# A change to a kernel

A Trainium2 kernel in Tile. Each change is traced through the code before it is run; then its result is given, and at the end why.

## The inputs

From the reference program:

~~~python
D_MODEL = 1024
BATCH = 1
SEQ = 512
DEPTH = 2
N_EVEN = (DEPTH + 1) // 2
N_ODD = DEPTH // 2
D_A = D_MODEL // 2
D_B = D_MODEL // 2
CONV_A = 31
CONV_B = 3
D_IN_EVEN = 2 * D_A + 3 * D_B
D_RNN = D_MODEL
RNN_BLOCK = 256
RNN_HEADS = D_RNN // RNN_BLOCK
CONV_C = 4
LRU_C = 8.0
N_EXPERTS = 16
N_EXPERT_GROUPS = 4
EXPERTS_PER_GROUP = N_EXPERTS // N_EXPERT_GROUPS
TOP_K = 2
D_EXPERT = D_MODEL
MOE_BLOCK = 128
LN_EPS = 1e-5
ALPHA = (2.0 * DEPTH) ** 0.25
BETA = (8.0 * DEPTH) ** -0.25
kernel_name = "hybrid_conformer_shortconv_rglru_grouped_moe_deepnorm"
_drawn_inputs = setup_inputs
def setup_inputs(seed: int = 0) -> dict:
    key = jax.random.key(seed)
    ks = jax.random.split(key, 26)
    nrm = lambda k, shape, s: jax.random.normal(k, shape, jnp.float32) * s
    a0 = jax.random.uniform(ks[19], (N_ODD, D_RNN), jnp.float32, 0.9, 0.999)
    s0 = a0 ** (1.0 / LRU_C)
    lam = jnp.log(s0) - jnp.log1p(-s0)
    return {
        "x": nrm(ks[0], (BATCH, SEQ, D_MODEL), 1.0),
        "ln1_g": 1.0 + nrm(ks[1], (DEPTH, D_MODEL), 0.02),
        "ln1_b": nrm(ks[2], (DEPTH, D_MODEL), 0.02),
        "ln2_g": 1.0 + nrm(ks[3], (DEPTH, D_MODEL), 0.02),
        "ln2_b": nrm(ks[4], (DEPTH, D_MODEL), 0.02),
        "even_w_in": nrm(ks[5], (N_EVEN, D_MODEL, D_IN_EVEN), D_MODEL ** -0.5),
        "even_a_dw": nrm(ks[6], (N_EVEN, CONV_A, D_A), CONV_A ** -0.5),
        "even_a_dw_b": nrm(ks[7], (N_EVEN, D_A), 0.02),
        "even_a_ln_g": 1.0 + nrm(ks[8], (N_EVEN, D_A), 0.02),
        "even_a_ln_b": nrm(ks[9], (N_EVEN, D_A), 0.02),
        "even_b_dw": nrm(ks[10], (N_EVEN, CONV_B, D_B), CONV_B ** -0.5),
        "even_w_out": nrm(ks[11], (N_EVEN, D_A + D_B, D_MODEL), BETA * (D_A + D_B) ** -0.5),
        "odd_w_in": nrm(ks[12], (N_ODD, D_MODEL, 2 * D_RNN), D_MODEL ** -0.5),
        "odd_c_dw": nrm(ks[13], (N_ODD, CONV_C, D_RNN), CONV_C ** -0.5),
        "odd_c_dw_b": nrm(ks[14], (N_ODD, D_RNN), 0.02),
        "odd_w_gate_a": nrm(ks[15], (N_ODD, RNN_HEADS, RNN_BLOCK, RNN_BLOCK), RNN_BLOCK ** -0.5),
        "odd_b_gate_a": nrm(ks[16], (N_ODD, RNN_HEADS, RNN_BLOCK), 0.02),
        "odd_w_gate_x": nrm(ks[17], (N_ODD, RNN_HEADS, RNN_BLOCK, RNN_BLOCK), RNN_BLOCK ** -0.5),
        "odd_b_gate_x": nrm(ks[18], (N_ODD, RNN_HEADS, RNN_BLOCK), 0.02),
        "odd_lam": lam,
        "odd_w_out": nrm(ks[20], (N_ODD, D_RNN, D_MODEL), BETA * D_RNN ** -0.5),
        "w_router": nrm(ks[21], (D_MODEL, N_EXPERTS), D_MODEL ** -0.5),
        "b_router": nrm(ks[22], (N_EXPERTS,), 0.01),
        "moe_w1": nrm(ks[23], (DEPTH, N_EXPERTS, D_MODEL, D_EXPERT), D_MODEL ** -0.5),
        "moe_w3": nrm(ks[24], (DEPTH, N_EXPERTS, D_MODEL, D_EXPERT), D_MODEL ** -0.5),
        "moe_w2": nrm(ks[25], (DEPTH, N_EXPERTS, D_EXPERT, D_MODEL), BETA * D_EXPERT ** -0.5),
    }
def setup_inputs(seed=0):
    import zlib
    import numpy as np
    out = dict(_drawn_inputs(seed))
    spreads = {}
    factors = {'even_a_ln_g': 3.03, 'even_a_ln_b': 4.335, 'odd_b_gate_a': 32.962, 'odd_b_gate_x': 8.0}
    for name, (base, spread) in spreads.items():
        noise = np.random.default_rng([zlib.crc32(name.encode()), seed]).standard_normal(out[name].shape)
        drawn = base * np.exp(spread * noise) if base else spread * noise
        out[name] = __import__('jax').numpy.asarray(drawn.astype(out[name].dtype))
    for name, factor in factors.items():
        out[name] = (out[name] * factor).astype(out[name].dtype)
    return out
~~~

## The kernel

This version passes the check below. Parts that the changes do not touch are left out, as marked.

~~~python
import math
from collections import deque
from contextlib import ExitStack
import concourse.bass as bass
import concourse.tile as tile
from concourse import mybir
from concourse.bass import ds
from concourse.masks import make_identity
from concourse._compat import with_exitstack
F32 = mybir.dt.float32
F32R = mybir.dt.float32r
BF = mybir.dt.bfloat16
I32 = mybir.dt.int32
AF = mybir.ActivationFunctionType
OP = mybir.AluOpType
AX = mybir.AxisListType
P = 128
T = 512
NT = T // P
D = 1024
KD = D // P
HALF = 512
E = 16
NG = 4
EPG = E // NG
EPS = 1e-5
ALPHA = 4.0 ** 0.25
LRU_C = 8.0
NV = 39
NW = 18
def pt(ap, p=P):
    return ap.rearrange("(k p) n -> p k n", p=p)
class Stream:
    def __init__(self, k, cap):
        self.k, self.cap = k, cap
        self.queue, self.live, self.ready = deque(), deque(), deque()
        self.lead = 0
        self.lo = k.nc.vector
    def plan(self, n, src):
        self.queue.append((n, src))
    def plan_cols(self, w, c):
        self.plan(KD, pt(w)[:, :, c * P:(c + 1) * P])
    def plan_rows(self, w, k):
        self.plan(1, pt(w)[:, k:k + 1])
    def plan_expert(self, w1, w3, w2):
        for h in range(2):
            for k in range(0, KD, 2):
                for w in (w1, w3):
                    self.plan(2, pt(w)[:, k:k + 2, h * HALF:(h + 1) * HALF])
        for k in range(KD):
            self.plan_rows(w2, k)
    def pump(self, cap=None):
        while self.queue and len(self.live) < (self.cap if cap is None else cap):
            n, src = self.queue.popleft()
            raw = self.k.V([P, n, D // n], F32, "raw")
            self.k.nc.sync.dma_start(raw, src)
            self.live.append((n, raw))
    def split(self):
        if not self.live:
            self.pump(1)
        n, raw = self.live.popleft()
        wh = self.k.V([P, n, D // n], F32R, "wh")
        wl = self.k.V([P, n, D // n], F32R, "wl")
        self.k.nc.scalar.activation(wh, raw, AF.Copy)
        self.lo.tensor_tensor(wl, raw, wh.bitcast(F32), op=OP.subtract)
        self.pump()
        return wh, wl
    def get(self):
        w = self.ready.popleft() if self.ready else self.split()
        self.ahead()
        return w
    def ahead(self):
        while len(self.ready) < self.lead and (self.live or self.queue):
            self.ready.append(self.split())
class Trunk:
    def __init__(self, ctx, tc, I, out, dbg=None):
        self.tc, self.nc, self.I, self.out = tc, tc.nc, I, out
        self.dbg = dbg or {}
        self.cp = ctx.enter_context(tc.tile_pool(name="consts", bufs=1))
        self.vp = ctx.enter_context(tc.tile_pool(name="vp", bufs=NV))
        self.wp = ctx.enter_context(tc.tile_pool(name="wp", bufs=NW))
        self.sp = ctx.enter_context(tc.tile_pool(name="small", bufs=3))
        self.pp = ctx.enter_context(tc.tile_pool(name="psum", bufs=8, space=bass.MemoryType.PSUM))
        self.n = 0
        self.kept = None
        self.ws = Stream(self, 4)
    def nm(self, s):
        self.n += 1
        return f"{s}{self.n}"
    def take(self, pool, shape, dt, s, tag):
        if self.kept is None:
            return pool.tile(list(shape), dt, name=self.nm(s), tag=tag)
        key = (tag, s, tuple(shape))
        if key not in self.kept:
            self.kept[key] = pool.tile(list(shape), dt, name=self.nm(s), tag=tag)
        return self.kept[key]
    def V(self, shape, dt=F32, s="v"):
        return self.take(self.vp, shape, dt, s, "v")
    def W(self, shape, dt=F32, s="w"):
        return self.take(self.wp, shape, dt, s, "w")
    def bank(self, shape=(P, HALF), s="b"):
        return self.take(self.pp, shape, F32, s, "b")
    def C(self, shape, dt=F32, s="c"):
        n = self.nm(s)
        return self.cp.tile(shape, dt, name=n, tag=n)
    def S(self, shape, dt=F32, s="s", bufs=3):
        return self.sp.tile(shape, dt, name=self.nm(s), tag=s, bufs=bufs)
    def hilo(self, hi, lo, src):
        self.nc.scalar.activation(hi, src, AF.Copy)
        self.nc.vector.tensor_tensor(lo, src, hi.bitcast(F32), op=OP.subtract)
    def consts(self):
        nc = self.nc
# ... lines 113 to 118 left out
        self.tri = self.C([P, P], BF)
        nc.gpsimd.affine_select(out=self.tri, in_=self.ones, pattern=[[1, P]], compare_op=OP.is_gt,
                                fill=0.0, base=0, channel_multiplier=-1)
        it = self.C([P, P], F32)
        nc.gpsimd.iota(it, pattern=[[1, P]], base=0, channel_multiplier=0,
                       allow_small_or_imprecise_dtypes=True)
        self.iota = self.C([P, P], BF)
        nc.vector.tensor_copy(self.iota, it)
        ip = self.C([P, 1], F32)
        nc.gpsimd.iota(ip, pattern=[[0, 1]], base=0, channel_multiplier=1,
                       allow_small_or_imprecise_dtypes=True)
        self.dum = self.C([P, 2], F32)
# ... lines 131 to 135 left out
        for t in range(NT):
            nc.gpsimd.memset(self.aux[:, t, :, 0:1], float(t))
        nc.vector.tensor_copy(self.aux[:, :, :, 1:2].rearrange("p t e o -> p (t e o)"),
                              ip[:, 0:1].broadcast_to([P, NT * E]))
        nc.gpsimd.memset(self.aux[:, :, :, 2:3], 1.0)
        self.mhalf = self.C([P, 8], F32)
        nc.vector.memset(self.mhalf, -0.5)
        self.wr = self.C([P, KD, E], F32)
        nc.gpsimd.dma_start(self.wr, pt(self.I["w_router"]))
        self.br = self.C([P, E], F32)
        br = self.I["b_router"]
        nc.gpsimd.dma_start(self.br, bass.AP(tensor=br.tensor, offset=br.offset, ap=[[0, P], [1, E]]))
    def param_rows(self, rows, width, q):
        src = self.V([P, 1024], F32, "prow")
        self.nc.vector.memset(src[:, 0:width], 0.0)
        o = 0
        for r in rows:
            q.dma_start(src[o:o + r.shape[0], 0:width], r)
            o += r.shape[0]
        return src, width, o
    def channel_params(self, src, width, n):
        nc = self.nc
        res = self.C([P, width // P, n])
        for c0 in range(0, width // P, 4):
            ps = self.bank([P, 4, P], "pp")
            for c in range(4):
                nc.tensor.transpose(ps[:, c], src[:, (c0 + c) * P:(c0 + c + 1) * P], self.ident)
            nc.vector.tensor_copy(res[:, c0:c0 + 4, :], ps[:, :, 0:n])
        return res
    def bcast_rows(self, vec, s):
        t = self.V([P, D], F32, s)
        self.nc.scalar.dma_start(t, bass.AP(tensor=vec.tensor, offset=vec.offset, ap=[[0, P], [1, D]]))
        return t
    def stats(self, parts):
        nc = self.nc
        st = self.S([P, 2, 6], F32, "bst")
        for h, q in enumerate(parts):
            nc.vector.bn_stats(st[:, h], q)
        mv = self.S([P, 5], F32, "mv", bufs=4)
        nc.vector.bn_aggr(mv[:, 0:2], st[:, 0:len(parts)])
        nc.vector.tensor_scalar(mv[:, 2:3], mv[:, 1:2], EPS, None, op0=OP.add)
        nc.gpsimd.tensor_tensor(mv[:, 3:4], mv[:, 2:3], self.mhalf[:, 0:1], op=OP.pow)
        return mv
    def halves(self, z):
        return [z[:, h * HALF:(h + 1) * HALF] for h in range(2)]
    def layer_norm(self, o, z, g, b):
        nc = self.nc
        mv = self.stats(self.halves(z))
        nc.vector.scalar_tensor_tensor(o, z, mv[:, 0:1], g, op0=OP.subtract, op1=OP.mult)
        nc.vector.scalar_tensor_tensor(o, o, mv[:, 3:4], b, op0=OP.mult, op1=OP.add)
    def turn_half(self, xs):
        res = []
        for b in range(KD // 2):
            ps = self.bank([P, 2, 2 * P], "xp")
            for j in range(2):
                for t, x in enumerate(xs):
                    self.nc.tensor.transpose(ps[:, j, t * P:(t + 1) * P],
                                             x[:, (2 * b + j) * P:(2 * b + j + 1) * P], self.ident)
            res.append(ps)
        return res
    def scaled(self, ps, b, gb, on_act):
        nc = self.nc
        v = self.W([P, 2, 2 * P], F32, "xv")
        for j in range(2):
            g = gb[:, 2 * b + j]
            if on_act:
                nc.scalar.activation(v[:, j], ps[:, j], AF.Identity, bias=g[:, 1:2], scale=g[:, 0:1])
            else:
                nc.vector.tensor_scalar(v[:, j], ps[:, j], g[:, 0:1], g[:, 1:2], op0=OP.mult, op1=OP.add)
        return v
    def split_half(self, xT, src, b, half):
        c = slice(half * 2 * P, (half + 1) * 2 * P)
        if b not in xT:
            xT[b] = [self.V([P, 2, T], F32R, "xT") for _ in range(2)]
        hi, lo = xT[b]
        self.hilo(hi[:, :, c], lo[:, :, c], src)
    def pairs_in(self, xT):
        return [(xT[k // 2][0][:, k % 2], xT[k // 2][1][:, k % 2]) for k in range(KD)]
    def mm3(self, ps, pairs):
        nc = self.nc
        n = len(pairs)
        for i, ((ah, al), (bh, bl)) in enumerate(pairs):
            nc.tensor.matmul(ps, ah, bh, start=(i == 0), stop=False)
            nc.tensor.matmul(ps, ah, bl, start=False, stop=False)
        for i, ((ah, al), (bh, bl)) in enumerate(pairs):
            nc.tensor.matmul(ps, al, bh, start=False, stop=(i == n - 1))
    def project_in(self, xT, w):
        wh, wl = w
        ps = self.bank()
        self.mm3(ps, [((wh[:, k], wl[:, k]), xT[k]) for k in range(KD)])
        return ps
    def out_begin(self, korder):
        self.wo, self.wo_left, self.po = {}, list(korder), {}
    def out_weights(self, n):
        for _ in range(min(n, len(self.wo_left))):
            self.wo[self.wo_left.pop(0)] = self.ws.get()
    def out_part(self, t, ks, mix, first, last):
        nc = self.nc
        if first:
            self.po[t] = [self.bank(), self.bank()]
        for i, k in enumerate(ks):
            while k not in self.wo:
                self.out_weights(1)
            mh, ml = mix(k, t)
            wh, wl = self.wo[k]
            for a, w in ((mh, wh), (ml, wh), (mh, wl)):
                for h in range(2):
                    nc.tensor.matmul(self.po[t][h], a, w[:, 0, h * HALF:(h + 1) * HALF],
                                     start=(first and i == 0 and a is mh and w is wh),
                                     stop=(last and i == len(ks) - 1 and w is wl))
    def out_finish(self, t, x, g, b):
        nc = self.nc
        z = self.V([P, D], F32, "z")
        for h, ps in enumerate(self.po.pop(t)):
            sl = slice(h * HALF, (h + 1) * HALF)
            nc.vector.scalar_tensor_tensor(z[:, sl], x[:, sl], ALPHA, ps, op0=OP.mult, op1=OP.add)
        self.layer_norm(z, z, g, b)
        return z
    def plan_even(self):
        self.order0 = []
        for i in range(4):
            self.order0 += [i, 4 + i]
        for i in range(4):
            self.order0 += [12 + i, 16 + i, 8 + i]
        ks = self.korder(0)
        for idx, c in enumerate(self.order0):
            self.ws.plan_cols(self.I["even_w_in"][0], c)
            if idx >= 16:
                for _ in range(2):
                    self.ws.plan_rows(self.I["even_w_out"][0], ks.pop(0))
    def korder(self, layer):
        return list(range(KD)) if layer else [4, 5, 6, 7, 0, 1, 2, 3]
    def conv_mixer(self, xT, prm):
        nc, ws = self.nc, self.ws
        W_A, B_A, W_B = 0, 31, 34
        self.out_begin(self.korder(0))
        self.mixb, self.conv = {}, {}
        todo, active = deque(), []
        def conv_v(i, av):
            acc = self.bank(s="cv")
            nc.vector.tensor_scalar(acc, av, prm[:, i, W_A + 30:W_A + 31], prm[:, i, B_A:B_A + 1],
                                    op0=OP.mult, op1=OP.add)
            yield
            for s in range(1, 31):
                nc.vector.scalar_tensor_tensor(acc[:, s:], av[:, 0:T - s], prm[:, i, 30 - s:31 - s],
                                               acc[:, s:], op0=OP.mult, op1=OP.add)
                yield
            sb = self.W([P, T], F32, "cacc")
            nc.scalar.activation(sb, acc, AF.Copy)
            self.conv[i] = sb
        def conv_g(i, av):
            acc = self.W([P, T], F32, "cacc")
            nc.scalar.activation(acc, av, AF.Identity, bias=prm[:, i, B_A:B_A + 1],
                                 scale=prm[:, i, W_A + 30:W_A + 31])
            self.conv[i] = acc
            for s in range(1, 31):
                tmp = self.W([P, T], F32, "ctmp")
                nc.scalar.activation(tmp[:, 0:T - s], av[:, 0:T - s], AF.Copy, scale=prm[:, i, 30 - s:31 - s])
                nc.gpsimd.tensor_tensor(acc[:, s:], acc[:, s:], tmp[:, 0:T - s], op=OP.add)
                yield
        def taps(n):
            while n > 0 and (active or todo):
                while todo and len(active) < 2:
                    active.append(todo.popleft())
                g = active.pop(0)
                try:
                    next(g)
                    active.append(g)
                    n -= 1
                except StopIteration:
                    pass
        side = None
        pend = {}
        for idx, c in enumerate(self.order0):
            ws.lo = nc.vector if idx < 3 else nc.gpsimd
            if idx == 14:
                ws.cap = 6
            ps = self.project_in(xT, ws.get())
            if idx >= 16:
                self.out_weights(2)
            if c < 4:
                pend["val"] = ps
            elif c < 8:
                i = c - 4
                av = self.W([P, T], F32, "av")
                nc.scalar.activation(av, ps, AF.Sigmoid)
                nc.vector.tensor_tensor(av, av, pend.pop("val"), op=OP.mult)
                if i == 0:
                    side = conv_g(i, av)
                else:
                    todo.append(conv_v(i, av))
            elif c >= 16:
                i = c - 16
                cx = pend.pop("c")
                nc.vector.tensor_tensor(cx, cx, ps, op=OP.mult)
                y = self.W([P, T], F32, "by")
                nc.vector.tensor_scalar(y, cx, prm[:, i, W_B + 2:W_B + 3], None, op0=OP.mult)
                for s in (1, 2):
                    nc.vector.scalar_tensor_tensor(y[:, s:], cx[:, 0:T - s], prm[:, i, W_B + 2 - s:W_B + 3 - s],
                                                   y[:, s:], op0=OP.mult, op1=OP.add)
                pend["y"] = y
            elif c >= 12:
                pend["c"] = self.W([P, T], F32, "cc")
                nc.scalar.activation(pend["c"], ps, AF.Copy)
            else:
                i = c - 8
                y = pend.pop("y")
                nc.vector.tensor_tensor(y, y, ps, op=OP.mult)
                m = self.V([P, 2, T], F32R, "mixb")
                self.hilo(m[:, 0], m[:, 1], y)
                self.mixb[4 + i] = m
            taps(6)
            for _ in range(2):
                if side is not None and next(side, 0) == 0:
                    side = None
        while side is not None:
            if next(side, 0) == 0:
                side = None
        taps(10 ** 6)
    def even_out(self, prm, x_src, g, b):
        nc = self.nc
        G_A, BE_A = 32, 33
        nt, am = {}, {}
        def norm(t):
            ps = self.bank()
            for i in range(4):
                nc.tensor.transpose(ps[:, i * P:(i + 1) * P], self.conv[i][:, t * P:(t + 1) * P], self.ident)
            mv = self.stats([ps])
            nt[t] = self.W([P, HALF], F32, "nt")
            nc.vector.tensor_scalar(nt[t], ps, mv[:, 0:1], mv[:, 3:4], op0=OP.subtract, op1=OP.mult)
        def back(t):
            ps = self.bank([P, 4, P])
            for i in range(4):
                nc.tensor.transpose(ps[:, i], nt[t][:, i * P:(i + 1) * P], self.ident)
            sl = self.W([P, 4, P], F32, "sl")
            for i in range(4):
                nc.scalar.activation(sl[:, i], ps[:, i], AF.Silu,
                                     bias=prm[:, i, BE_A:BE_A + 1], scale=prm[:, i, G_A:G_A + 1])
            am[t] = self.V([P, 2, 4, P], F32R, "mixa")
            self.hilo(am[t][:, 0], am[t][:, 1], sl)
        def mix(k, t):
            if k < 4:
                return am[t][:, 0, k], am[t][:, 1, k]
            return tuple(self.mixb[k][:, j, t * P:(t + 1) * P] for j in range(2))
        A, B = [0, 1, 2, 3], [4, 5, 6, 7]
        x1 = {}
        def finish(t):
            x1[t] = self.out_finish(t, x_src(t), g, b)
        self.out_part(0, B, mix, True, False)
        self.out_part(1, B, mix, True, False)
# ... lines 386 to 393 left out
        back(2)
        finish(0)
        back(3)
        self.out_part(1, A, mix, False, True)
        finish(1)
        self.out_part(2, A, mix, False, True)
        self.router_tile(0, x1.pop(0))
        finish(2)
        self.out_part(3, B, mix, True, False)
        self.router_tile(1, x1.pop(1))
        self.out_part(3, A, mix, False, True)
        self.router_tile(2, x1.pop(2))
        finish(3)
        self.router_tile(3, x1.pop(3), True)
    def plan_odd(self):
        I, ws = self.I, self.ws
        w_in = I["odd_w_in"][0]
        for c in (8, 9):
            ws.plan_cols(w_in, c)
        for hp in range(2):
            for w in (I["odd_w_gate_a"], I["odd_w_gate_x"]):
                ws.plan(4, w[0][2 * hp:2 * hp + 2].rearrange("h (k p) n -> p (h k) n", p=P))
            for c in ((10, 11, 12) if hp == 0 else (13, 14, 15)):
                ws.plan_cols(w_in, c)
        for c in range(8):
            ws.plan_cols(w_in, c)
        for k in self.korder(1):
            ws.plan_rows(I["odd_w_out"][0], k)
    def lru_scale(self, lam):
        nc, n = self.nc, KD
        t = self.C([P, 8, n])
        nc.vector.tensor_scalar(t[:, 0], lam, -1.0, None, op0=OP.mult)
        nc.vector.tensor_tensor(t[:, 1], t[:, 0], lam, op=OP.min)
        nc.vector.memset(t[:, 2], math.e)
        nc.gpsimd.tensor_tensor(t[:, 3], t[:, 2], t[:, 1], op=OP.pow)
        nc.vector.tensor_scalar(t[:, 4], t[:, 3], 2.0, None, op0=OP.add)
        nc.vector.reciprocal(t[:, 4], t[:, 4])
        nc.vector.tensor_tensor(t[:, 4], t[:, 3], t[:, 4], op=OP.mult)
        nc.vector.tensor_tensor(t[:, 5], t[:, 4], t[:, 4], op=OP.mult)
        nc.vector.memset(t[:, 6], 1.0 / 19.0)
        for c in range(17, 0, -2):
            nc.vector.tensor_tensor(t[:, 6], t[:, 6], t[:, 5], op=OP.mult)
            nc.vector.tensor_scalar(t[:, 6], t[:, 6], 1.0 / c, None, op0=OP.add)
        nc.vector.tensor_tensor(t[:, 6], t[:, 6], t[:, 4], op=OP.mult)
        nc.vector.tensor_scalar(t[:, 7], t[:, 0], 0.0, LRU_C / 2, op0=OP.max, op1=OP.mult)
        nc.vector.scalar_tensor_tensor(t[:, 7], t[:, 6], LRU_C, t[:, 7], op0=OP.mult, op1=OP.add)
        return t[:, 7]
    def rglru_mixer(self, xT, prm, lsc):
        nc, ws, v = self.nc, self.ws, self.nc.vector
        W_C, B_C, B_GA, B_GX = 0, 4, 5, 6
        hs, self.mixo = {}, {}
        xc, xch = {}, {}
        wg = {}
        work = deque()
        def recurrence(h, tp, sq, t1):
            hv = self.V([P, 2, T], F32, "hv")
            for i in range(2):
                aa = self.W([P, T], F32, "aa")
                v.tensor_scalar(tp[i], tp[i], 1.0, None, op0=OP.add)
                v.reciprocal(tp[i], tp[i])
                yield 3.7
                v.tensor_scalar(aa, tp[i], 2.0, -1.0, op0=OP.mult, op1=OP.add)
                v.tensor_tensor(tp[i], tp[i], sq[i], op=OP.mult)
                v.tensor_tensor(t1[i], t1[i], tp[i], op=OP.mult)
                yield 1.6
                v.tensor_tensor_scan(hv[:, i], aa, t1[i], 0.0, op0=OP.mult, op1=OP.add)
                hs[2 * h + i] = hv[:, i]
                yield 1.1
        def spend(budget, until=None):
            while work and (until not in hs if until is not None else budget > 0):
                c = next(work[0], None)
                if c is None:
                    work.popleft()
                else:
                    budget -= c
        def gates(h):
            tp, sq, t1 = [], [], []
            for i in range(2):
                j = 2 * h + i
                got = []
                for w, bias in ((wg[h // 2][0], B_GA), (wg[h // 2][1], B_GX)):
                    wh, wl = w
                    c0, k0 = i * P, 2 * (h % 2)
                    ps = self.bank()
                    self.mm3(ps, [((wh[:, k0 + q, c0:c0 + P], wl[:, k0 + q, c0:c0 + P]), xch[2 * h + q])
                                  for q in range(2)])
                    s = self.W([P, T], F32, "gt")
                    nc.scalar.activation(s, ps, AF.Sigmoid, bias=prm[:, j, bias:bias + 1])
                    got.append(s)
                nc.scalar.activation(got[0], got[0], AF.Tanh, scale=lsc[:, j:j + 1])
                nc.gpsimd.tensor_tensor(got[1], got[1], xc.pop(j), op=OP.mult)
                tp.append(got[0])
                t1.append(got[1])
            for i in range(2):
                s = self.W([P, T], F32, "sq")
                nc.scalar.activation(s, tp[i], AF.Sqrt, scale=4.0)
                sq.append(s)
            work.append(recurrence(h, tp, sq, t1))
        for idx, c in enumerate(list(range(8, 16)) + list(range(8))):
            if c in (10, 13):
                wg[len(wg)] = (ws.get(), ws.get())
            ps = self.project_in(xT, ws.get())
            if c >= 8:
                j = c - 8
                x = self.W([P, T], F32, "xc")
                v.tensor_scalar(x, ps, prm[:, j, W_C + 3:W_C + 4], prm[:, j, B_C:B_C + 1],
                                op0=OP.mult, op1=OP.add)
                for s in range(1, 4):
                    v.scalar_tensor_tensor(x[:, s:], ps[:, 0:T - s], prm[:, j, W_C + 3 - s:W_C + 4 - s],
                                           x[:, s:], op0=OP.mult, op1=OP.add)
                xc[j] = x
                m = self.V([P, 2, T], F32R, "xch")
                self.hilo(m[:, 0], m[:, 1], x)
                xch[j] = (m[:, 0], m[:, 1])
                spend(4.0)
                if j >= 3 and j % 2 == 1:
                    gates(j // 2 - 1)
            else:
                if c == 0:
                    gates(3)
                    wg.clear()
                    ws.cap = 3
                    self.out_begin(self.korder(1))
                y = self.W([P, T], F32, "gy")
                nc.scalar.activation(y, ps, AF.Gelu_apprx_tanh)
                spend(0, until=c)
                v.tensor_tensor(y, y, hs[c], op=OP.mult)
                m = self.V([P, 2, T], F32R, "mixo")
                self.hilo(m[:, 0], m[:, 1], y)
                self.mixo[c] = m
                spend(3.0)
    def odd_out(self, x_src, g, b):
        def mix(k, t):
            return tuple(self.mixo[k][:, j, t * P:(t + 1) * P] for j in range(2))
        ks = self.korder(1)
        x1 = {}
        for t in range(NT):
            self.out_part(t, ks[:6], mix, True, False)
            if t:
                self.router_tile(t - 1, x1.pop(t - 1))
            self.out_part(t, ks[6:], mix, False, True)
            x1[t] = self.out_finish(t, x_src(t), g, b)
        self.router_tile(NT - 1, x1.pop(NT - 1), True)
    def router_begin(self):
        self.lg = self.bank([P, NT, E], "lg")
        self.x1d = self.tc.dram_tile([T, D], F32, name=self.nm("x1d"))
        self.acc = self.tc.dram_tile([T + P, D], F32, name=self.nm("acc"))
    def router_tile(self, t, x1, last=False):
        nc = self.nc
        nc.gpsimd.dma_start(self.x1d[t * P:(t + 1) * P], x1)
        xT = self.V([P, KD, P], F32, "x1T")
        for h in range(2):
            ps = self.bank()
            for i in range(4):
                k = 4 * h + i
                nc.tensor.transpose(ps[:, i * P:(i + 1) * P], x1[:, k * P:(k + 1) * P], self.ident)
            o = xT[:, 4 * h:4 * h + 4].rearrange("p k n -> p (k n)")
            if h and last:
                nc.vector.tensor_copy(o, ps)
            else:
                nc.scalar.activation(o, ps, AF.Copy)
        for k in range(KD):
            nc.tensor.matmul(self.lg[:, t], xT[:, k], self.wr[:, k], start=(k == 0), stop=(k == KD - 1))
        ax = self.V([P, D], F32, "ax")
        nc.scalar.activation(ax, x1, AF.Copy, scale=ALPHA)
        nc.gpsimd.dma_start(self.acc[t * P:(t + 1) * P], ax)
        if t == 0:
            nc.gpsimd.dma_start(self.acc[T:T + P], ax)
    def route(self):
        nc, v = self.nc, self.nc.vector
        G4 = NT * NG
        def s(n, w=None, dt=F32):
            nm = self.nm("rt")
            return self.sp.tile([P, NT, n] if w is None else [P, n, w], dt, name=nm, tag=f"rt{n}_{w}_{dt}",
                                bufs={E: 8, 1: 8}.get(n if w is None else 0, 3))
        def b(ap, n):
            return ap.broadcast_to([P, ap.shape[1], n])
        def first_max(x, n):
            m = s(1)
            v.tensor_reduce(m, x, axis=AX.X, op=OP.max)
            eq = s(n)
            v.tensor_tensor(eq, x, b(m, n), op=OP.is_equal)
            v.tensor_tensor(eq, eq, self.desc[:, None, 0:n].broadcast_to([P, NT, n]), op=OP.mult)
            q = s(1)
            v.tensor_reduce(q, eq, axis=AX.X, op=OP.max)
            v.tensor_tensor(eq, eq, b(q, n), op=OP.is_equal)
            return m, eq
        L = s(E)
        v.tensor_tensor(L, self.lg, self.br[:, None, :].broadcast_to([P, NT, E]), op=OP.add)
        m = s(1)
        v.tensor_reduce(m, L, axis=AX.X, op=OP.max)
        v.tensor_tensor(L, L, b(m, E), op=OP.subtract)
        th = s(E)
        nc.scalar.activation(th, L, AF.Tanh, scale=0.5)
# ... lines 588 to 608 left out
        def bg(x):
            return x.rearrange("p t g -> p (t g)")[:, :, None].broadcast_to([P, G4, EPG])
        v.tensor_tensor(pmg, pg, bg(sel), op=OP.mult)
        v.tensor_tensor(pmg, pmg, bg(off), op=OP.add)
        m1, a1 = first_max(pm, E)
        v.scalar_tensor_tensor(pm, a1, -4.0, pm, op0=OP.mult, op1=OP.add)
        m2, a2 = first_max(pm, E)
        A = s(E)
        v.tensor_tensor(A, a1, a2, op=OP.add)
        ab = s(E, None, BF)
        v.tensor_copy(ab, A)
        ps = self.bank([P, 2, NT, E], "ps")
# ... lines 621 to 625 left out
        self.pos = self.S([P, NT, E], F32, "pos", bufs=2)
# ... lines 627 to 633 left out
        v.tensor_tensor(a1, a1, b(m1, E), op=OP.mult)
        v.tensor_tensor(a2, a2, b(m2, E), op=OP.mult)
        v.tensor_tensor(a1, a1, a2, op=OP.add)
# ... lines 637 to 655 left out
    def slots(self, cols):
        nc, v = self.nc, self.nc.vector
        n = len(cols)
        ps = self.bank([P, n, 6], "sl")
        for i, (pos, aux) in enumerate(cols):
            S = self.W([P, NT, P], BF, "S")
# ... lines 662 to 677 left out
    def gather(self, slot):
        xe = self.V([P, D], F32, "xe")
        self.nc.gpsimd.indirect_dma_start(
            out=xe, out_offset=None, in_=self.x1d[:, :],
            in_offset=bass.IndirectOffsetOnAxis(ap=slot[0], axis=0))
        return xe
    def expert_in(self, xe):
        nc = self.nc
        th = self.V([P, KD, P], F32R, "xeh")
        tl = self.V([P, KD, P], F32R, "xel")
        for h in range(2):
            ps = self.bank([P, 4, P])
            for i in range(4):
                k = 4 * h + i
                nc.tensor.transpose(ps[:, i], xe[:, k * P:(k + 1) * P], self.ident)
            self.hilo(th[:, 4 * h:4 * h + 4], tl[:, 4 * h:4 * h + 4], ps)
        return th, tl
    def mm_unit(self, pss, stat, w, first, last):
        nc = self.nc
        wh, wl = w
        n = len(stat)
        for a, q, end in ((0, wh, False), (1, wh, False), (0, wl, True)):
            for i in range(n):
                for j, ps in enumerate(pss):
                    nc.tensor.matmul(ps, stat[i][a], q[:, i, j * HALF:(j + 1) * HALF],
                                     start=(first and i == 0 and a == 0 and not end),
                                     stop=(last and i == n - 1 and end))
    def expert(self, xeT, get, hook):
        nc = self.nc
        th, tl = xeT
        xs = [(th[:, k], tl[:, k]) for k in range(KD)]
        hts, hm = {}, {}
        def hidden(h, p1, p3):
            s = self.W([P, HALF], F32, f"hs{h}")
            nc.scalar.activation(s, p1, AF.Silu)
            nc.vector.tensor_tensor(s, s, p3, op=OP.mult)
            hm[h] = s
        def turn(h):
            ps = self.bank([P, 4, P])
            for i in range(4):
                nc.tensor.transpose(ps[:, i], hm[h][:, i * P:(i + 1) * P], self.ident)
            m = self.V([P, 2, 4, P], F32R, f"ht{h}")
            self.hilo(m[:, 0], m[:, 1], ps)
            for i in range(4):
                hts[4 * h + i] = (m[:, 0, i], m[:, 1, i])
# ... lines 723 to 740 left out
        return ys
    def scatter(self, ys, slot):
        nc = self.nc
        y = self.V([P, D], F32, "y")
        for h in range(2):
            nc.scalar.activation(y[:, h * HALF:(h + 1) * HALF], ys[h], AF.Identity, scale=slot[2])
        nc.gpsimd.indirect_dma_start(
            out=self.acc[:, :], out_offset=bass.IndirectOffsetOnAxis(ap=slot[1], axis=0),
            in_=y, in_offset=None, compute_op=OP.add)
    def moe(self, layer):
        nc, tc = self.nc, self.tc
        slots, nxt = {}, {}
        def fill(es):
            for e, s in zip(es, self.slots([(self.pos[:, :, e], lambda t, e=e: self.aux[:, t, e])
                                            for e in es])):
                slots[e] = s
# ... lines 757 to 761 left out
        self.ws.cap = 24
        for e in range(E):
            if e == E - 1:
                with tc.If(self.nextra > 0):
# ... lines 766 to 770 left out
                    self.kept = None
            def hook(u):
                if u == 0 and e + 1 < E:
                    nxt["xe"] = self.gather(slots[e + 1])
                if u == 4 and e % 4 == 1 and e + 3 < E:
                    fill(list(range(e + 3, e + 7)))
                if u == 13 and e + 1 < E:
                    nxt[e + 1] = self.expert_in(nxt.pop("xe"))
                if e == E - 2:
                    if u == 0:
                        self.ws.cap = 8
                    if u == 20:
                        self.place_rows(slots[E - 1][3])
                if e == E - 1:
                    if u == 2:
                        self.base_begin()
                    if 10 <= u < 14:
                        self.base_split(u - 10)
                    if u == 21:
                        self.ws.lead = 0
# ... lines 791 to 803 left out
    def place_rows(self, tok):
        nc = self.nc
        it = self.W([P, T], F32, "it")
        nc.gpsimd.iota(it, pattern=[[1, T]], base=0, channel_multiplier=0, allow_small_or_imprecise_dtypes=True)
        self.place = self.W([P, T], F32R, "place")
        nc.vector.tensor_scalar(self.place, it, tok, None, op0=OP.is_equal)
    def base_begin(self):
        nc = self.nc
        self.bz, self.bs, self.bp = [], {}, {}
        for t in range(NT):
            z = self.V([P, D], F32, "az")
            nc.gpsimd.dma_start(z, self.acc[t * P:(t + 1) * P])
            self.bz.append(z)
    def base_split(self, t):
        z = self.bz[t]
        h, l = self.V([P, D], F32R, "azh"), self.V([P, D], F32R, "azl")
        self.hilo(h, l, z)
        self.bs[t] = (h, l)
        self.bz[t] = None
    def base_mm(self, t):
        self.bp[t] = [self.bank(), self.bank()]
        for h, ps in enumerate(self.bp[t]):
            for i, q in enumerate(self.bs[t]):
                self.nc.tensor.matmul(ps, self.identr, q[:, h * HALF:(h + 1) * HALF], start=(i == 0), stop=False)
    def total(self, t):
        if t not in self.bp:
            self.base_mm(t)
        pss = self.bp.pop(t)
        for i, q in enumerate(self.yhl):
            for h, ps in enumerate(pss):
                self.nc.tensor.matmul(ps, self.place[:, t * P:(t + 1) * P], q[:, h], start=False, stop=(i == 1))
        return pss
    def extra(self, layer, it):
        nc, v, I = self.nc, self.nc.vector, self.I
# ... lines 838 to 842 left out
        v.tensor_reduce(g[:, 1:2], f[:, 0], axis=AX.X, op=OP.max)
        v.tensor_tensor(g[:, 2:3], g[:, 1:2], it, op=OP.subtract)
        v.tensor_scalar(g[:, 2:3], g[:, 2:3], float(P), -float(P + 1), op0=OP.mult, op1=OP.add)
        v.tensor_scalar(it, it, 1.0, None, op0=OP.add)
# ... lines 847 to 851 left out
        t = self.S([P, NT, E], F32, "xp", bufs=1)
        v.scalar_tensor_tensor(t, self.pos, 1.0, f[:, 1:2].broadcast_to([P, NT, E]), op0=OP.add, op1=OP.mult)
        pos = self.S([P, NT], F32, "xpos", bufs=1)
        v.tensor_reduce(pos, t, axis=AX.X, op=OP.add)
        v.tensor_scalar(pos, pos, g[:, 2:3], None, op0=OP.add)
        ax = self.W([P, NT, 6, E], F32, "xax")
        v.tensor_tensor(ax.rearrange("p t c e -> p (t c) e"),
# ... lines 859 to 862 left out
        v.tensor_copy(a6, af)
        slot, = self.slots([(pos, lambda t: a6[:, t])])
        xe = self.gather(slot)
        st = Stream(self, 1)
        st.lead = 0
        st.plan_expert(*(I[n][layer][ds(er, 1)].rearrange("o k n -> (o k) n")
                         for n in ("moe_w1", "moe_w3", "moe_w2")))
        self.scatter(self.expert(self.expert_in(xe), st.get, lambda u: None), slot)
    def auxT(self):
        t = self.W([P, NT, 6, E], F32, "xat")
        for i in range(NT):
            self.nc.vector.tensor_copy(t[:, i], self.aux[:, i].rearrange("p e c -> p c e"))
        return t.rearrange("p t c e -> p (t c) e")
@with_exitstack
def build(ctx, tc, I, out, dbg=None, stop=None):
# ... lines 878 to 880 left out
    ws = k.ws
    xt = []
    for t in range(NT):
        x = k.V([P, D], F32, "x")
        nc.sync.dma_start(x, I["x"][0][t * P:(t + 1) * P])
        xt.append(x)
    k.plan_even()
    for layer in range(2):
# ... lines 889 to 895 left out
    k.consts()
    xT = {}
    for h in range(2):
        for b, ps in enumerate(k.turn_half(xt[2 * h:2 * h + 2])):
            k.split_half(xT, ps, b, h)
    xt = None
    xT = k.pairs_in(xT)
    prm = k.channel_params(*rows0)
    rows1 = k.param_rows([I["odd_c_dw"][0], I["odd_c_dw_b"], I["odd_b_gate_a"].rearrange("o h n -> o (h n)"),
                          I["odd_b_gate_x"].rearrange("o h n -> o (h n)"), I["odd_lam"],
                          I["ln2_g"][0:1], I["ln2_b"][0:1]], 1024, nc.gpsimd)
    g1 = k.bcast_rows(I["ln1_g"][0], "g1")
    b1 = k.bcast_rows(I["ln1_b"][0], "b1")
    k.router_begin()
    ws.cap, ws.lead = 14, 2
    k.conv_mixer(xT, prm)
    xT = None
    ws.lo = nc.vector
    prm1 = k.channel_params(*rows1)
    lsc = k.lru_scale(prm1[:, :, 7])
    def x_src(t):
        x = k.V([P, D], F32, "xr")
        nc.scalar.dma_start(x, I["x"][0][t * P:(t + 1) * P])
        return x
    k.even_out(prm, x_src, g1, b1)
    g1 = b1 = None
    ws.cap = 24
    ws.pump()
    k.route()
    k.moe(0)
    x2d = tc.dram_tile([T, D], F32, name="x2d")
    xT, ns, mvs, turned = {}, [], [], []
    gb = prm1[:, :, 8:10]
    def normalise(t):
        mv, pss = mvs[t]
        nc.vector.scalar_tensor_tensor(mv[:, 4:5], mv[:, 0:1], -1.0, mv[:, 3:4], op0=OP.mult, op1=OP.mult)
        n = k.V([P, D], F32, "n2")
        for q, ps in zip(k.halves(n), pss):
            nc.scalar.activation(q, ps, AF.Identity, bias=mv[:, 4:5], scale=mv[:, 3:4])
        nc.scalar.dma_start(x2d[t * P:(t + 1) * P], n)
        ns.append(n)
    for t in range(NT + 1):
        if t < NT:
            pss = k.total(t)
            if t == 0:
                k.base_mm(NT - 1)
            mvs.append((k.stats(pss), pss))
        if t:
            normalise(t - 1)
    ws.lead, ws.lo = 2, nc.gpsimd
    ws.ahead()
    for h in range(2):
        turned.append(k.turn_half(ns[2 * h:2 * h + 2]))
    for b in range(KD // 2):
        v1 = k.scaled(turned[1][b], b, gb, False)
        k.split_half(xT, k.scaled(turned[0][b], b, gb, True), b, 0)
        k.split_half(xT, v1, b, 1)
    ns = mvs = turned = None
    xT = k.pairs_in(xT)
    g2 = k.bcast_rows(I["ln2_g"][0], "g2")
    b2 = k.bcast_rows(I["ln2_b"][0], "b2")
    g1 = k.bcast_rows(I["ln1_g"][1], "g1")
    b1 = k.bcast_rows(I["ln1_b"][1], "b1")
    k.router_begin()
    ws.lo, ws.cap = nc.gpsimd, 5
    k.rglru_mixer(xT, prm1, lsc)
    xT = None
    ws.lo = nc.vector
    def x_src(t):
        x = k.V([P, D], F32, "xr")
        nc.scalar.dma_start(x, x2d[t * P:(t + 1) * P])
        nc.gpsimd.tensor_tensor(x, x, g2, op=OP.mult)
        nc.gpsimd.tensor_tensor(x, x, b2, op=OP.add)
        return x
    k.odd_out(x_src, g1, b1)
    g1 = b1 = g2 = b2 = None
    ws.cap = 24
    ws.pump()
    k.route()
    k.moe(1)
    g2 = k.bcast_rows(I["ln2_g"][1], "g2")
    b2 = k.bcast_rows(I["ln2_b"][1], "b2")
    for t in range(NT):
        pss = k.total(t)
        mv = k.stats(pss)
        z = k.V([P, D], F32, "z2")
        for h, q in enumerate(k.halves(z)):
            nc.vector.scalar_tensor_tensor(q, pss[h], mv[:, 0:1], k.halves(g2)[h], op0=OP.subtract, op1=OP.mult)
        nc.vector.scalar_tensor_tensor(z, z, mv[:, 3:4], b2, op0=OP.mult, op1=OP.add)
        nc.sync.dma_start(out[0][t * P:(t + 1) * P], z)
_INS = ['x', 'ln1_g', 'ln1_b', 'ln2_g', 'ln2_b', 'even_w_in', 'even_a_dw', 'even_a_dw_b', 'even_a_ln_g',
        'even_a_ln_b', 'even_b_dw', 'even_w_out', 'odd_w_in', 'odd_c_dw', 'odd_c_dw_b', 'odd_w_gate_a',
        'odd_b_gate_a', 'odd_w_gate_x', 'odd_b_gate_x', 'odd_lam', 'odd_w_out', 'w_router', 'b_router',
        'moe_w1', 'moe_w3', 'moe_w2']
_OUT = ((1, 512, 1024), 'float32')
def kernel(**inputs):
# ... lines 992 to 998 left out
    for name in _INS:
        a = _np.ascontiguousarray(inputs[name])
        arrays[f"in_{name}_dram"] = a
        aps[name] = nc.dram_tensor(f"in_{name}_dram", a.shape, _mybir.dt.from_np(a.dtype), kind="ExternalInput").ap()
    shape, dtype = _OUT
    out = nc.dram_tensor("out_0_dram", shape, _mybir.dt.from_np(_np.dtype(dtype)), kind="ExternalOutput").ap()
# ... lines 1005 to 1009 left out
~~~

## The check

Each version is built for the chip and then run in the instruction-level simulator with its race detector on. The run must end, and the outputs must be finite and agree with the reference within bounds. A version can fail by a data race, a semaphore race, a deadlock, NaN or inf, wrong values, a read of memory that it has not written, or a refusal by the build. The simulator fills memory that was never written with NaN and refuses most reads of bytes that still belong to an earlier tile. Tile gives a tile its slot at its first write; tiles of one tag take their slots in the order in which the code first writes them, while other ready work may be reordered; a deadlock over slots is found when the kernel is built.

## Change 1, to the kernel above

~~~diff
--- before.py
+++ after.py
@@ -35,7 +35,7 @@
         self.k, self.cap = k, cap
         self.queue, self.live, self.ready = deque(), deque(), deque()
         self.lead = 0
-        self.lo = k.nc.vector
+        self.low(k.nc.vector)
     def plan(self, n, src):
         self.queue.append((n, src))
     def plan_cols(self, w, c):
@@ -62,9 +62,12 @@
         wh = self.k.V([P, n, D // n], F32R, "wh")
         wl = self.k.V([P, n, D // n], F32R, "wl")
         self.k.nc.scalar.activation(wh, raw, AF.Copy)
-        self.lo.tensor_tensor(wl, raw, wh.bitcast(F32), op=OP.subtract)
+        self.lo[0].tensor_tensor(wl, raw, wh.bitcast(F32), op=OP.subtract)
+        self.lo.rotate(-1)
         self.pump()
         return wh, wl
+    def low(self, *engines):
+        self.lo = deque(engines)
     def get(self):
         w = self.ready.popleft() if self.ready else self.split()
         self.ahead()
@@ -307,7 +310,8 @@
         side = None
         pend = {}
         for idx, c in enumerate(self.order0):
-            ws.lo = nc.vector if idx < 3 else nc.gpsimd
+            if idx in (0, 3):
+                ws.low(nc.gpsimd if idx else nc.vector)
             if idx == 14:
                 ws.cap = 6
             ps = self.project_in(xT, ws.get())
@@ -407,17 +411,21 @@
         self.router_tile(3, x1.pop(3), True)
     def plan_odd(self):
         I, ws = self.I, self.ws
+        self.order1 = ("x0 a0 x1 i0 x2 g0 x3 y0 x4 g1 a1 x5 y1 i1 x6 g2 y2 x7 o y3 g3 o y4 o y5 o y6 o y7").split()
         w_in = I["odd_w_in"][0]
-        for c in (8, 9):
-            ws.plan_cols(w_in, c)
-        for hp in range(2):
-            for w in (I["odd_w_gate_a"], I["odd_w_gate_x"]):
-                ws.plan(4, w[0][2 * hp:2 * hp + 2].rearrange("h (k p) n -> p (h k) n", p=P))
-            for c in ((10, 11, 12) if hp == 0 else (13, 14, 15)):
-                ws.plan_cols(w_in, c)
-        for c in range(8):
-            ws.plan_cols(w_in, c)
-        for k in self.korder(1):
+        ks = self.korder(1)
+        for s in self.order1:
+            n = int(s[1:] or 0)
+            if s[0] == "x":
+                ws.plan_cols(w_in, KD + n)
+            elif s[0] == "y":
+                ws.plan_cols(w_in, n)
+            elif s[0] in "ai":
+                w = I["odd_w_gate_a" if s[0] == "a" else "odd_w_gate_x"][0]
+                ws.plan(4, w[2 * n:2 * n + 2].rearrange("h (k p) n -> p (h k) n", p=P))
+            elif s[0] == "o":
+                ws.plan_rows(I["odd_w_out"][0], ks.pop(0))
+        for k in ks:
             ws.plan_rows(I["odd_w_out"][0], k)
     def lru_scale(self, lam):
         nc, n = self.nc, KD
@@ -438,13 +446,13 @@
         nc.vector.tensor_scalar(t[:, 7], t[:, 0], 0.0, LRU_C / 2, op0=OP.max, op1=OP.mult)
         nc.vector.scalar_tensor_tensor(t[:, 7], t[:, 6], LRU_C, t[:, 7], op0=OP.mult, op1=OP.add)
         return t[:, 7]
-    def rglru_mixer(self, xT, prm, lsc):
+    def rglru_mixer(self, xT, prm, lsc, hook):
         nc, ws, v = self.nc, self.ws, self.nc.vector
         W_C, B_C, B_GA, B_GX = 0, 4, 5, 6
         hs, self.mixo = {}, {}
         xc, xch = {}, {}
         wg = {}
-        work = deque()
+        ys, work = {}, deque()
         def recurrence(h, tp, sq, t1):
             hv = self.V([P, 2, T], F32, "hv")
             for i in range(2):
@@ -459,13 +467,26 @@
                 v.tensor_tensor_scan(hv[:, i], aa, t1[i], 0.0, op0=OP.mult, op1=OP.add)
                 hs[2 * h + i] = hv[:, i]
                 yield 1.1
-        def spend(budget, until=None):
-            while work and (until not in hs if until is not None else budget > 0):
-                c = next(work[0], None)
-                if c is None:
-                    work.popleft()
+        def finish(c):
+            y = ys.pop(c)
+            v.tensor_tensor(y, y, hs.pop(c), op=OP.mult)
+            m = self.V([P, 2, T], F32R, "mixo")
+            self.hilo(m[:, 0], m[:, 1], y)
+            self.mixo[c] = m
+        def spend(budget):
+            while budget > 0:
+                c = len(self.mixo)
+                if c in ys and c in hs:
+                    finish(c)
+                    budget -= 1.2
+                elif work:
+                    cost = next(work[0], None)
+                    if cost is None:
+                        work.popleft()
+                    else:
+                        budget -= cost
                 else:
-                    budget -= c
+                    break
         def gates(h):
             tp, sq, t1 = [], [], []
             for i in range(2):
@@ -489,40 +510,40 @@
                 nc.scalar.activation(s, tp[i], AF.Sqrt, scale=4.0)
                 sq.append(s)
             work.append(recurrence(h, tp, sq, t1))
-        for idx, c in enumerate(list(range(8, 16)) + list(range(8))):
-            if c in (10, 13):
-                wg[len(wg)] = (ws.get(), ws.get())
-            ps = self.project_in(xT, ws.get())
-            if c >= 8:
-                j = c - 8
+        self.out_begin(self.korder(1))
+        for pos, item in enumerate(self.order1):
+            kind, n = item[0], int(item[1:] or 0)
+            hook(item)
+            if kind == "x":
+                ps = self.project_in(xT, ws.get())
                 x = self.W([P, T], F32, "xc")
-                v.tensor_scalar(x, ps, prm[:, j, W_C + 3:W_C + 4], prm[:, j, B_C:B_C + 1],
+                v.tensor_scalar(x, ps, prm[:, n, W_C + 3:W_C + 4], prm[:, n, B_C:B_C + 1],
                                 op0=OP.mult, op1=OP.add)
                 for s in range(1, 4):
-                    v.scalar_tensor_tensor(x[:, s:], ps[:, 0:T - s], prm[:, j, W_C + 3 - s:W_C + 4 - s],
+                    v.scalar_tensor_tensor(x[:, s:], ps[:, 0:T - s], prm[:, n, W_C + 3 - s:W_C + 4 - s],
                                            x[:, s:], op0=OP.mult, op1=OP.add)
-                xc[j] = x
+                xc[n] = x
                 m = self.V([P, 2, T], F32R, "xch")
                 self.hilo(m[:, 0], m[:, 1], x)
-                xch[j] = (m[:, 0], m[:, 1])
-                spend(4.0)
-                if j >= 3 and j % 2 == 1:
-                    gates(j // 2 - 1)
-            else:
-                if c == 0:
-                    gates(3)
-                    wg.clear()
-                    ws.cap = 3
-                    self.out_begin(self.korder(1))
+                xch[n] = (m[:, 0], m[:, 1])
+                spend(1.5)
+            elif kind == "y":
+                ps = self.project_in(xT, ws.get())
                 y = self.W([P, T], F32, "gy")
                 nc.scalar.activation(y, ps, AF.Gelu_apprx_tanh)
-                spend(0, until=c)
-                v.tensor_tensor(y, y, hs[c], op=OP.mult)
-                m = self.V([P, 2, T], F32R, "mixo")
-                self.hilo(m[:, 0], m[:, 1], y)
-                self.mixo[c] = m
+                ys[n] = y
+                spend(4.0)
+            elif kind in "ai":
+                wg.setdefault(n, []).append(ws.get())
+            elif kind == "g":
+                gates(n)
+                if n % 2:
+                    wg.pop(n // 2)
                 spend(3.0)
-    def odd_out(self, x_src, g, b):
+            else:
+                self.out_weights(1)
+        spend(1000)
+    def odd_out(self, xs, g, b):
         def mix(k, t):
             return tuple(self.mixo[k][:, j, t * P:(t + 1) * P] for j in range(2))
         ks = self.korder(1)
@@ -532,7 +553,7 @@
             if t:
                 self.router_tile(t - 1, x1.pop(t - 1))
             self.out_part(t, ks[6:], mix, False, True)
-            x1[t] = self.out_finish(t, x_src(t), g, b)
+            x1[t] = self.out_finish(t, xs.pop(0), g, b)
         self.router_tile(NT - 1, x1.pop(NT - 1), True)
     def router_begin(self):
         self.lg = self.bank([P, NT, E], "lg")
@@ -910,7 +931,7 @@
     ws.cap, ws.lead = 14, 2
     k.conv_mixer(xT, prm)
     xT = None
-    ws.lo = nc.vector
+    ws.low(nc.vector)
     prm1 = k.channel_params(*rows1)
     lsc = k.lru_scale(prm1[:, :, 7])
     def x_src(t):
@@ -932,7 +953,6 @@
         n = k.V([P, D], F32, "n2")
         for q, ps in zip(k.halves(n), pss):
             nc.scalar.activation(q, ps, AF.Identity, bias=mv[:, 4:5], scale=mv[:, 3:4])
-        nc.scalar.dma_start(x2d[t * P:(t + 1) * P], n)
         ns.append(n)
     for t in range(NT + 1):
         if t < NT:
@@ -942,7 +962,8 @@
             mvs.append((k.stats(pss), pss))
         if t:
             normalise(t - 1)
-    ws.lead, ws.lo = 2, nc.gpsimd
+    ws.lead = 2
+    ws.low(nc.gpsimd)
     ws.ahead()
     for h in range(2):
         turned.append(k.turn_half(ns[2 * h:2 * h + 2]))
@@ -950,25 +971,36 @@
         v1 = k.scaled(turned[1][b], b, gb, False)
         k.split_half(xT, k.scaled(turned[0][b], b, gb, True), b, 0)
         k.split_half(xT, v1, b, 1)
-    ns = mvs = turned = None
-    xT = k.pairs_in(xT)
     g2 = k.bcast_rows(I["ln2_g"][0], "g2")
     b2 = k.bcast_rows(I["ln2_b"][0], "b2")
-    g1 = k.bcast_rows(I["ln1_g"][1], "g1")
-    b1 = k.bcast_rows(I["ln1_b"][1], "b1")
+    for t in range(NT):
+        nc.gpsimd.tensor_tensor(ns[t], ns[t], g2, op=OP.mult)
+        nc.gpsimd.tensor_tensor(ns[t], ns[t], b2, op=OP.add)
+        nc.gpsimd.dma_start(x2d[t * P:(t + 1) * P], ns[t])
+    ns = mvs = turned = g2 = b2 = None
+    xT = k.pairs_in(xT)
     k.router_begin()
-    ws.lo, ws.cap = nc.gpsimd, 5
-    k.rglru_mixer(xT, prm1, lsc)
+    ws.cap = 5
+    ws.low(nc.vector)
+    late = []
+    def hook(item):
+        if item == "x3":
+            ws.low(nc.gpsimd, nc.vector)
+        if item == "y4":
+            late.append(k.bcast_rows(I["ln1_g"][1], "g1"))
+            late.append(k.bcast_rows(I["ln1_b"][1], "b1"))
+        if item == "y5":
+            for t in range(NT):
+                x = k.V([P, D], F32, "xr")
+                nc.scalar.dma_start(x, x2d[t * P:(t + 1) * P])
+                late.append(x)
+    k.rglru_mixer(xT, prm1, lsc, hook)
     xT = None
-    ws.lo = nc.vector
-    def x_src(t):
-        x = k.V([P, D], F32, "xr")
-        nc.scalar.dma_start(x, x2d[t * P:(t + 1) * P])
-        nc.gpsimd.tensor_tensor(x, x, g2, op=OP.mult)
-        nc.gpsimd.tensor_tensor(x, x, b2, op=OP.add)
-        return x
-    k.odd_out(x_src, g1, b1)
-    g1 = b1 = g2 = b2 = None
+    ws.low(nc.vector)
+    ws.lead = 0
+    k.odd_out(late[2:], late[0], late[1])
+    ws.lead = 2
+    late.clear()
     ws.cap = 24
     ws.pump()
     k.route()
~~~

### Trace

1. The hunks in order:
   - `Stream.__init__`, `split` and `low`: `lo` becomes a deque of engines that rotates once per split. It chooses who writes the `wl` tiles (tag "v").
   - `conv_mixer`: the engine is set at idx 0 and 3 only.
   - `plan_odd`: a new weight order, from the string `order1`.
   - `rglru_mixer`: the loop over `order1`, `finish`, a new `spend`, `hook`, and `out_begin` moved to the start. It touches tags "v", "w" and "b".
   - `odd_out`: takes a list `xs`.
   - `build`: `low` calls; `ns` scaled in place by `g2`/`b2` on gpsimd and stored to `x2d` from the gpsimd queue; `g1`, `b1` and four `xr` tiles loaded inside the mixer; `lead` 0 around `odd_out`.

2. Engine deque. `self.lo[0].tensor_tensor(...)` then `self.lo.rotate(-1)`: with one engine the rotation is a no-op, with two it alternates. `low` is a method of the class, so its call in `__init__` resolves, also for the Stream made in `extra`. Could an old `ws.lo = nc.vector` remain and break `[0]`? Every printed assignment is replaced. Parts of `build` and `moe` are left out, and no printed line shows a leftover. Both engines read `raw` and `wh` from SBUF, with no PSUM operand for gpsimd.

3. Order of weights. The plan and the mixer walk the same string, and each of "x", "y", "a", "i" plans one item and calls `ws.get()` once. Each "o" plans one row and calls `out_weights(1)`, hence one get. There are 5 "o", and three rows follow from `for k in ks`. First trips: x0 col 8, a0 gates, x1 col 9, i0 gates. The last trip is "y7", col 7, then rows 5, 6 and 7. `out_part(0, ks[:6])` gets row 5, and `ks[6:]` gets rows 6 and 7. The FIFO agrees.

4. Shapes of gate weights: `w[2n:2n+2]` rearranged to [128, 4, 256], the raw tile is [P, 4, 1024//4]. `wg[n]` is the list [a pair, i pair], as `wg[h // 2][0]` and `[1]` read it.

5. Does each gate have its inputs?
   - g0 follows x0, x1, a0, i0.
   - g1 follows x2, x3.
   - g2 follows x4, x5, a1, i1.
   - g3 follows x6, x7.

   `wg.pop(n // 2)` runs after g1 and g3, when that pair's last reader has been written. `xc.pop(j)` finds its key.

6. `spend` by hand (costs 3.7, 1.6, 1.1 per channel, 1.2 for a finish).
   - g0: 3.7. x3: 1.6. y0: scan 0, finish(0), 3.7 of channel 1.
   - x4: 1.6. g1: scan 1, then r1 begins. x5: 1.6.
   - y1: finish(1), scan 2, 3.7. x6: 1.6. g2: scan 3, r2 begins.
   - y2: finish(2), 1.6, scan 4, 3.7. x7: 1.6. y3: finish(3), scan 5, r2 ends.
   - g3: 3.7. y4: finish(4), 1.6, scan 6, 3.7. y5: finish(5), 1.6, scan 7.
   - y6: finish(6). y7: finish(7).

   `c = len(self.mixo)` keeps the order 0..7, `hs.pop(c)` follows its scan, and the `else: break` ends the loop. `mixo` is complete before `odd_out`.

7. Tag "v", 39 slots. Is there a slot cycle? At the y5 get, after its hook: xT 8, mixo 5, hv 2, wo 6, g1/b1/xr 6, y5 pair 2, the ready row pair 2, raws 5. That is 36, plus the split's two, 38. Fits.

8. At the y6 get: xT 8, mixo 6, hv 1, wo 8, late 6, y6 pair 2, row 4 pair 2, raws 5 make 38. The split of y7 needs `wh` (39) and `wl` (40), one too many in code order. Does the wait close a circle? The y6 pair is last read by `project_in` of y6, whose matmuls need that pair, xT and a bank, all independent of the y7 split. They are ready work on TensorE and may go first, so the pair frees two slots and `wl` follows.

9. At the next "o": xT 8, mixo 7, hv 1, wo 10, late 6, y7 pair 2, raws 5 make 39, and `wh` of row 5 is the 40th. Slots come back from y7's matmuls, which need only the y7 pair (already written), xT and a bank. They release the pair and all eight xT tiles. The first writes ahead of row 5 are served: mixo 6 is written with the y6 pair gone, 38 + 1 = 39. No circle. This is tight and rests on the scheduler passing the blocked write.

10. `odd_out`: `lead` is 0, so `ahead` does not refill. mixo 8 + wo 16 + late 6 + raws 5 = 35. z0 is 36 and xr 0 ends there; `x1T` and `ax` reach 37. z1 takes xr 1's place in turn. Within 39. Afterwards `lead = 2` restores what `moe` had.

11. Tag "w", 18 slots. Around g1: three channels of xc 2..4, r0's remaining three, `gt` 4, `sq` 2, one `aa`: about 13. Around g2: xc 4..6, r1's three, 4 + 2 and `aa`: again about 13. A `gy` lives from its item to `finish` inside the same item, since step 6 finishes each at once. No shortage.

12. Tag "b". Each `project_in` bank is read by the `xc` ops or by Gelu, each gate bank by Sigmoid, before long. `turned` holds 8 banks as before, with its `scaled` loop unchanged. `lg` takes its bank only at its first matmul, in `odd_out`, where two banks per `po[t]` and single router banks fit.

13. In-place scaling: `turn_half` reads `ns` into PSUM first in the code, and the gpsimd multiply by `g2` comes later. Tile tracks that write-after-read, so `xT` gets the unscaled n that `gb` scales. The residual is n*g2+b2, as the old `x_src` formed it after the load. The operands are [128,1024] F32 in SBUF, legal for GpSimd. Each multiply and add keeps partitions, and Tile places the waits.

14. `x2d`: written by the four gpsimd DMAs, read by scalar DMAs in the hook at "y5". Queue order proves nothing; the Trainium skill on DMA engines says a dependent DMA must wait on the first one's semaphore. Tile tracks the DRAM tile and puts in that wait. Each read takes the same rows `t*P:(t+1)*P`, all written before. `late[2:]` after the y4 pair gives the four xr in order t.

15. Removed pieces: the old `x_src` for layer 1 and its `g2`/`b2` readers go together; the layer-0 `x_src` still serves `even_out`. `g2` and `b2` are loaded anew after `moe(1)`. `out_begin` at the mixer's start resets `wo` before the first "o", and the even layer's weights are already consumed.

16. Forecast: the values are the same arithmetic in another order, and all reads have a prior write. The riskiest access is the 40th "v" tile at the y6 and following "o" splits; it is closed by the matmuls in `project_in`, which need no later slot. A pass is expected, with a slot deadlock as the main residual risk.

Verdict before the run: it passes the check (chance of passing: 82 in 100).

### Result

The version passed the check.

## Why change 1 passed

A near version deadlocked:

~~~text
DeadlockException: Deadlock detected!
Tile z2075_8973 (needed by I-8974, InstTensorScalarPtr from kernel.py::254) is waiting for a slot of tag 'v' of pool 'vp' (bufs=39); all of that tag's slots are held by b12025_8718, g12024_8716, mixo1930_8249, mixo1964_8428, mixo1992_8566, mixo2008_8658, mixo2031_8754, mixo2045_8812, mixo2054_8859, mixo2063_8902, raw2057_8866, raw2060_8872, raw2068_8941, raw2071_8953, raw2074_8965, wh1987_8532, wh2000_8618, wh2021_8710, wh2033_8764, wh2046_8819, wh2055_8862, wh2058_8868, wh2066_8937, wh2069_8949, wh2072_8961, wl1988_8533, wl2001_8619, wl2022_8711, wl2034_8765, wl2047_8820, wl2056_8863, wl2059_ [cut]
[cut]
~~~

From that version to this one:

~~~diff
--- before.py
+++ after.py
@@ -998,5 +998,7 @@
     xT = None
     ws.low(nc.vector)
+    ws.lead = 0
     k.odd_out(late[2:], late[0], late[1])
+    ws.lead = 2
     late.clear()
     ws.cap = 24
~~~

The place that decides between the two versions is the first write of a `z` tile in `out_finish` during `odd_out`. All eight `wo` pairs are needed by every `t`, all eight `mixo` tiles stay, and the four `xr` tiles plus `g1` and `b1` are loaded before. With five raws that is 16 + 8 + 6 + 5 = 35 of 39 slots of tag "v", so `z` is the 36th.

`ws.lead = 0` before `k.odd_out(late[2:], late[0], late[1])` keeps it there. `get` calls `ahead`, which with lead 0 splits nothing, so the two ready pairs drain into rows 5 and 6 and row 7 is split on demand.

Without the line, each `get` refills `ready` to two. Once row 7 is taken, two pairs planned after it occupy four more slots: 39. The message shows this: ten `wh` tiles, eight `mixo`, five raws, `b12025` and `g12024`; the list is cut, and the rest is likely ten `wl` and four `xr`. The waiting `z2075` cannot get a slot, because each `xr` is released only after its own `z` is written, and the ready pairs are read only by later weight users. The rule, a slot is taken at first write in code order, is from the statement of the check; the slot list, as far as it is printed, is from the message.

On a chip. No chip run of this version is shown, and a pass in the simulator leaves that open.

The trace in hindsight. The forecast was right. Step 10 decided it: it counted 35 slots with lead 0 and fitted `z` as the 36th. One phrase there is false: "z1 takes xr 1's place in turn". The write of z1 reads xr 1, so z1 needs a slot before xr 1 is released; with z0, `x1T` and `ax` all still held, z1 would be the 38th, still inside 39. The counts of 36, 38 and 39 in steps 7 to 9 recount correctly. The result settles the doubt of steps 8 and 9 whether the 40th tile closes a circle: the build found none. Steps 2 and 14 leaned partly on left-out lines or on Tile placing the waits; the run found no fault there.

To carry over. When a change loads tiles earlier into a pool that a prefetcher also fills, count the slots at the next first write with the prefetcher's look-ahead pairs included, and check that some held tile can be released without that write.
